# Two-layer transformer trunk: mixed attention, memory attention, gated feed-forward, norms

A Trainium2 kernel in Tile, and a series of changes to it. Each change is traced through the code, then its result is given.

Each layer adds attention to the residual rows `res` and then runs `ffn`, which builds the hidden units in eleven steps of 256 and keeps each in two `hslot` tiles whose tags cycle through `raw`, `whi`, `wlo` and `hx`. Operands are split into a high and a low F32R part, so `mm3` forms a product from three TensorE matmuls into a PSUM bank that VectorE adds to `res`. While a unit is built, the generator `down_chunks` multiplies an earlier part by its down weights, row by row. The last part is done row by row in the order of `LAST`, where `f` finishes and normalises a row, `d` resumes the pending generator and `e` starts the next layer's projection. Tile orders reads and writes by the traced code, and a tile waits at its first write until a slot of its tag is free.

## The inputs

The reference program's inputs, by name, type and shape:

~~~text
x: float32 [1, 512, 1024]
mem: float32 [1, 256, 1024]
rel_bias: float32 [32, 12]
norm_mix: float32 [2, 1024]
norm_ffn: float32 [2, 1024]
norm_mem: float32 [2, 1024]
w_mem_kv: float32 [2, 1024, 512]
w_out: float32 [2, 1024, 1024]
ffn_gate: float32 [2, 1024, 2816]
ffn_up: float32 [2, 1024, 2816]
ffn_down: float32 [2, 2816, 1024]
nsa_w_in: float32 [1, 1024, 1828]
nsa_gate_b: float32 [1, 36]
nsa_cmp_pos_k: float32 [1, 32, 64]
nsa_cmp_pos_v: float32 [1, 32, 64]
nsa_cmp_k_w1: float32 [1, 2048, 256]
nsa_cmp_k_b1: float32 [1, 256]
nsa_cmp_k_w2: float32 [1, 256, 64]
nsa_cmp_k_b2: float32 [1, 64]
nsa_cmp_v_w1: float32 [1, 2048, 256]
nsa_cmp_v_b1: float32 [1, 256]
nsa_cmp_v_w2: float32 [1, 256, 64]
nsa_cmp_v_b2: float32 [1, 64]
dsa_w_in: float32 [1, 1024, 712]
dsa_q_norm: float32 [1, 256]
dsa_kv_norm: float32 [1, 128]
dsa_w_q_up: float32 [1, 256, 768]
dsa_w_uk: float32 [1, 128, 12, 64]
dsa_w_uv: float32 [1, 128, 12, 64]
dsa_w_q_idx: float32 [1, 256, 512]
dsa_kidx_norm: float32 [1, 64]
norm_final: float32 [1024]
~~~

## The kernel

This version passes the check below. Parts that the changes do not touch are left out, as marked.

~~~python
import math
from contextlib import ExitStack
import concourse.bass as bass
import concourse.tile as tile
from concourse import mybir
from concourse._compat import with_exitstack
F32 = mybir.dt.float32
F32R = mybir.dt.float32r
AF = mybir.ActivationFunctionType
OP = mybir.AluOpType
AX = mybir.AxisListType
PSUM = bass.MemoryType.PSUM
T, D, NT, KD = 512, 1024, 4, 8
H, DH, NMEM, MEML = 12, 64, 4, 256
DFF = 2816
NEG = -1e30
EPS = 1e-6
NB, MAXD, EXACT = 32, 2048, 16
RW = 640
SW = 512
CW = 912
NCMP, CL, CS, CHID = 31, 32, 16, 256
TOPK = 128
WB0 = 3
WBH0 = 2
WBF = 3
CHUNK = (2, 5, 3, 4)
CHUNKE = (5, 3)
LAST = "f0 f1 d2 d3 f2 e0 f3 e1 e2 e3"
RQ = 6
WB1 = 2
EH = 6
WE = 6
PTM = 100000
SBE = 2
PTE = 2
TKO = (1,2,3)
# ... lines 38 to 41 left out
OT = 2
BANKS = dict(s=2, t=3, o=2, f=1)
ORD0 = "kmwsmcmxqdmygrezfv"
CBD = 0
MSB0 = 3
ORDH = ("a2","3","","4b5","","","c","","","","","")
PP0 = ("s","t","oo","fot","st")
PH0 = ("s","t","o","f","st")
PF = ("sst","","","t","t","o","f")
LAG = 3
SP1 = False
RL = 3
# ... lines 54 to 57 left out
QMO = 0
PT = ("st","t","","fst","o")
MSP = ((0,0),(0,0))
XSP = (1,1)
MWK = ((0,0),(0,1))
PQE = (0,0,1,0,1,1)
PRE_ = (0,0,0,1)
SPL = ()
PPQ = (0,)
PPK = (0,1,2)
PRB = 1
NPL = ()
OTP = 0
UNITS = 1
RAB = 0
ORDL = "tvtvtvtvtmtmtmtmhuhuhuhuhuhuhuhuhhtttt"
NSP = (0,1)
# ... lines 75 to 80 left out
def buckets():
    out = []
    for d in range(T):
        if d < EXACT:
            out.append(d)
        else:
            out.append(min(NB - 1, EXACT + int(math.log(d / EXACT) / math.log(MAXD / EXACT) * (NB - EXACT))))
    return out
def _pool(tc, **k):
    return tc.tile_pool(**({} if 'space' in k else dict(reuse_waits='tile')), **k)
@with_exitstack
def tile_trunk(ctx: ExitStack, tc: tile.TileContext, A, out):
# ... lines 93 to 98 left out
    WP = {}
    def weights(wb, rb=2, over=False):
# ... lines 101 to 106 left out
        WP.update(es=es, w=wb, r=rb, p=es.enter_context(tc.tile_pool(name=nm("wp"), bufs=1, side="right", reuse_waits="tile")))
    HS = {}
    def hslots(fp, order):
        HS.update(fp=fp, order=order, n=0)
    def hslot(dt=F32R):
        tag = HS["order"][HS["n"] % len(HS["order"])]
        HS["n"] += 1
        where = HS["fp"] if tag == "hx" else WP["h"]
        return where.tile([128, 1024], dt, name=nm("hh"), tag=tag, bufs=2)
    class Two:
        def __init__(self, a, b):
            self.t = a, b
        def __getitem__(self, at):
            p, k, n = at
            if isinstance(k, slice):
                return self.t[k.start // 4][p, 0:k.stop - k.start, n]
            return self.t[k // 4][p, k % 4, n]
    class Lent:
        def __init__(self, own, lent):
            self.own, self.lent = own, lent
        def tile(self, shape, dt, name=None, tag=None, bufs=1):
            if tag in self.lent:
                if isinstance(self.lent[tag], list):
                    self.lent[tag].append(self.lent[tag].pop(0))
                    where, tag, bufs = self.lent[tag][-1]
                else:
                    where, tag, bufs = self.lent[tag]
                return where.tile(shape, dt, name=name, tag=tag, bufs=bufs)
            return self.own.tile(shape, dt, name=name, tag=tag, bufs=bufs)
    def nm(s):
        uid[0] += 1
        return f"{s}_{uid[0]}"
    def f(ap):
        return ap.bitcast(F32)
    def small(shape, tag, bufs=4):
        return const.tile(shape, F32, name=nm(tag), tag=tag, bufs=bufs)
    ident = const.tile([128, 128], F32, name="ident")
    pool.iota(ident, pattern=[[1, 128]], base=0, channel_multiplier=-1, allow_small_or_imprecise_dtypes=True)
    dve.tensor_scalar(ident, ident, 0.0, None, op0=OP.is_equal)
    mhalf = const.tile([128, 4], F32, name="mhalf")
    pool.memset(mhalf, -0.5)
    row31 = const.tile([128, 1], F32, name="row31")
# ... lines 149 to 151 left out
    PS = {}
    psum = ctx.enter_context(tc.tile_pool(name="psum", bufs=1, space=PSUM))
    def bank(role):
        tags = PS[role]
        PS[role] = tags[1:] + tags[:1]
        return psum.tile([128, 512], F32, name=nm(role), tag=tags[0], bufs=BANKS[tags[0]])
    def phase(s, t, o, f, x, X="", Z=""):
        PS.update(s=s, t=t, o=o, f=f, x=x, X=X, Z=Z)
    def bcast_rows(src, n, dst):
        dma(dst, bass.AP(tensor=src.tensor, offset=src.offset, ap=[[0, dst.shape[0]], [1, n]]))
    def gain(src, where, bufs=1):
        g = where.tile([128, D], F32, name=nm("g"), tag="g", bufs=bufs)
        bcast_rows(src, D, g)
        return g
    def row_rstd(src, scr):
        ss = small([128, 1], "ss")
        act.activation(scr, src, AF.Square, accum_out=ss)
        r = small([128, 1], "rstd")
        pool.tensor_scalar(r, ss, 1.0 / D, EPS, op0=OP.mult, op1=OP.add)
        pool.tensor_tensor(r, r, mhalf[:, 0:1], op=OP.pow)
        return r
    def norm_steps(g, np_, use, by_pool, use_half=None):
        part = {}
        def pre(t):
            sq = np_.tile([128, 512], F32, name=nm("sq"), tag="sq", bufs=1)
            s0 = small([128, 1], "ss0")
            act.activation(sq, res[t][:, 0:512], AF.Square, accum_out=s0)
            part[t] = small([128, 1], "ss1")
            pool.tensor_scalar(part[t], s0, 1.0, D * EPS, op0=OP.mult, op1=OP.add)
        def after(t):
            xn = np_.tile([128, D], F32, name=nm("xn"), tag="xn", bufs=2)
            s1 = small([128, 1], "ss2")
            act.activation(xn[:, 512:1024], res[t][:, 512:1024], AF.Square, accum_out=s1)
            r = small([128, 1], "rstd")
            pool.tensor_scalar(r, s1, part[t], 1.0 / D, op0=OP.add, op1=OP.mult)
            pool.tensor_tensor(r, r, mhalf[:, 0:1], op=OP.pow)
            for j in range(2):
                scale_half(res[t], r, g, xn, j, by_pool[j])
                if use_half:
                    use_half(t, xn, j)
            if use:
                use(t, xn)
        return pre, after
    def scale_half(src, r, g, dst, j, by_pool):
        c = slice(j * 512, (j + 1) * 512)
        if by_pool:
            pool.tensor_scalar(dst[:, c], src[:, c], r, 0.0, op0=OP.mult, op1=OP.add)
            pool.tensor_mul(dst[:, c], dst[:, c], g[:, c])
        else:
            dve.scalar_tensor_tensor(dst[:, c], src[:, c], r, g[:, c], op0=OP.mult, op1=OP.mult)
    def scale_row(src, r, g, dst, by_pool=(0, 0)):
        for j in range(2):
            scale_half(src, r, g, dst, j, by_pool[j])
    def split(src, hi, lo):
        act.copy(hi, src)
        dve.tensor_sub(lo, src, f(hi))
    def to_T(src, hi, lo, t):
        for k0 in (0, 4):
            p = bank("x")
            for k in range(4):
                pe.transpose(p[:, k * 128:(k + 1) * 128], src[:, (k0 + k) * 128:(k0 + k + 1) * 128], ident)
            q = slice(t * 128, (t + 1) * 128)
            split(p.rearrange("p (k q) -> p k q", k=4), hi[:, k0:k0 + 4, q], lo[:, k0:k0 + 4, q])
    def split_pool(src, hi, lo):
        pool.tensor_scalar(hi, src, 1.0, 0.0, op0=OP.mult, op1=OP.add)
        pool.tensor_sub(lo, src, f(hi))
    def split_ap(src, hi, lo):
        act.copy(hi, src)
        pool.tensor_sub(lo, src, f(hi))
    ENG = split, split_ap, split_pool
    def wpieces(rv, by_col, eng=split):
# ... lines 223 to 229 left out
        for ca, cb in cuts:
            v = rv[:, ca, cb]
            m = v.shape[1] * v.shape[2]
            hi, lo = [WP["p"].tile([128, 1024], F32R, name=nm(x), tag=x, bufs=WP["w"])
# ... lines 234 to 238 left out
    def wraw(n, where=None):
        assert n <= 1024
        if where is not None:
            return rq(where)
        return WP["p"].tile([128, 1024], F32, name=nm("raw"), tag="raw", bufs=WP["r"])
    def rq(fp, dt=F32):
        return fp.tile([128, 1024], dt, name=nm("rq"), tag="rq", bufs=RQ)
    def wsplit(src, by_col, where=None, eng=split):
        a, b = src.shape[1], src.shape[2]
        rv = wraw(a * b, where)[:, :a * b].rearrange("p (a b) -> p a b", b=b)
        dma(rv, src)
        return wpieces(rv, by_col, eng)
    def mm3(o, ah, al, bh, bl, start, stop):
        pe.matmul(o, ah, bh, start=start, stop=False)
        pe.matmul(o, ah, bl, start=False, stop=False)
        pe.matmul(o, al, bh, start=False, stop=stop)
    def proj_T(xh, xl, nk, W, n, evac, N=512, tag="f", eng=split, where=None):
        step = min(512, 1024 // nk // 128 * 128)
        for c0 in range(0, n, step):
            cn = min(step, n - c0)
            ws = wsplit(W[:, c0:c0 + cn].rearrange("(k p) c -> p k c", p=128), True, where, eng=eng)
            for m, (wh, wl) in enumerate(ws):
# ... lines 261 to 263 left out
                evac(c0 // 128 + m, o)
    def proj_tok(xh, xl, nk, load, n, evac, step, nt=NT, tag="f"):
        ks = []
        for k0 in range(0, nk, step):
            ks += [(wh[:, j, :], wl[:, j, :]) for wh, wl in load(k0, min(step, nk - k0)) for j in range(wh.shape[1])]
        for t in range(nt):
# ... lines 270 to 273 left out
            evac(t, o)
    def rows(W, where=None, eng=split):
        return lambda k0, kn: wsplit(W[k0 * 128:(k0 + kn) * 128, :].rearrange("(k p) c -> p k c", p=128), False,
                                     where, eng=eng)
    def stack_hl(p, scale, dsts):
        a, b = dsts
        act.activation(a[0:64], p[0:64], AF.Copy, scale=scale)
        dve.scalar_tensor_tensor(a[64:128], p[0:64], scale, f(a[0:64]), op0=OP.mult, op1=OP.subtract)
        act.activation(b[64:128], p[64:128], AF.Copy, scale=scale)
        dve.scalar_tensor_tensor(b[0:64], p[64:128], scale, f(b[64:128]), op0=OP.mult, op1=OP.subtract)
    def dup_hl(p, hi, lo):
        for s in (slice(0, 64), slice(64, 128)):
            act.copy(hi[s], p)
            dve.tensor_sub(lo[s], p, f(hi[s]))
    scrd = dram.tile([H, RW], F32, name="relrow")
    skd = dram.tile([H, 128, SW], F32, name="relskew")
    def build_rows(rp):
        rb = rp.tile([NB, H], F32, name="rb")
        dma(rb, A["rel_bias"])
        bk = rp.tile([NB, T], F32, name="bk")
# ... lines 294 to 303 left out
        pc = rp.tile([NB, 1], F32, name="pc")
# ... lines 305 to 308 left out
        row = rp.tile([H, RW], F32, name="row")
# ... lines 310 to 312 left out
    def build_skew():
        a = scrd[:]
        dma(skd, bass.AP(tensor=a.tensor, offset=a.offset + 127, ap=[[RW, H], [-1, 128], [1, SW]]))
    def skew(dst, h, n, a=0):
        dma(dst, skd[h, :, a:a + n])
    def mem_kv(i, xm, rs, wk, kv, mt, f32=False, where=None, inplace=False):
        kmh, kml, vm = kv
        g = gain(A["norm_mem"][i], wk)
        for t in range(2):
            xn = xm[t] if inplace else wk.tile([128, D], F32, name=nm("xn"), tag="xn", bufs=2)
            scale_row(xm[t], rs[t], g, xn, MSP[i])
            to_T(xn, mt[0], mt[1], t)
        W = A["w_mem_kv"][i]
        def ek(m, p):
            for s in range(2):
                dup_hl(p[s * 64:(s + 1) * 64], kmh[:, 2 * m + s, :], kml[:, 2 * m + s, :])
        proj_T(mt[0], mt[1], KD, W[:, 0:256], 256, ek, N=MEML, eng=ENG[MWK[i][0]], where=where)
        def ev(t, p):
            v = p.rearrange("p (h d) -> p h d", h=NMEM)
            if f32:
                act.copy(vm[:, t], v)
                return
            act.copy(vm[t][:, :, 0:64], v)
            dve.tensor_sub(vm[t][:, :, 64:128], v, f(vm[t][:, :, 0:64]))
        proj_tok(mt[0], mt[1], KD, rows(W[:, 256:512], where, ENG[MWK[i][1]]), 256, ev, 4, nt=2)
    def o_evac(o, odd, st, work, dsth, dstl, n, bufs=1):
        s = slice(64, 128) if odd else slice(0, 64)
        if not odd:
            st["tmp"] = work.tile([128, n], F32, name=nm("otmp"), tag="otmp", bufs=bufs)
            st["cf"] = work.tile([128, n], F32, name=nm("ocat"), tag="ocat", bufs=bufs)
# ... lines 343 to 346 left out
    def pt_piece(work, blocks, bufs, by_pool=False, wide=4):
# ... lines 348 to 352 left out
        hi = work.tile([128, w], F32R, name=nm("pth"), tag="pth", bufs=bufs)
        lo = work.tile([128, w], F32R, name=nm("ptl"), tag="ptl", bufs=bufs)
        if by_pool:
            c = work.tile([128, 512], F32, name=nm("ptf"), tag="ptf", bufs=1)
# ... lines 357 to 361 left out
    def av(o, v, pth, ptl, start, stop):
        if start:
            pe.matmul(o, v, pth, start=True, stop=False)
        pe.matmul(o[0:64], v[:, 0:64], ptl, start=False, stop=False)
        if not start:
            pe.matmul(o, v, pth, start=False, stop=stop)
    def pt_f32(work, blocks, bufs, wide):
# ... lines 369 to 372 left out
        c = work.tile([128, 128 * wide], F32, name=nm("ptf"), tag="ptf", bufs=bufs)
# ... lines 374 to 376 left out
    PTC = [0]
    def mem_attend(qm, kv, work, dst, f32=False):
        kmh, kml, vm = kv
        for pr in range(2):
            for hp in range(2):
                P = []
                for j in range(2):
# ... lines 384 to 395 left out
                    e = work.tile([128, 512], F32, name=nm("msb"), tag="msb", bufs=4 if f32 else MSB0)
# ... lines 397 to 427 left out
    def head_attend(nb, pr, q, kh, kl, v, M, fac, neg, identr, o, started, work, sbb, ptb, wide=4, rows_=None):
# ... lines 429 to 433 left out
        E = {}
        for br in range(nb):
            sb = work.tile([128, w[0] + w[1]], F32, name=nm("sb"), tag=f"sb{pr}", bufs=sbb)
            E[0, br], E[1, br] = sb[:, :w[0]], sb[:, w[0]:]
        for j in range(2):
# ... lines 439 to 445 left out
            for brs, rh, rl in groups:
# ... lines 447 to 456 left out
                if neg is not None and i in NPL:
                    Mi = work.tile([128, n], F32, name=nm("Mn"), tag=f"mn{i}", bufs=2)
# ... lines 459 to 494 left out
    def out_units(stage, W, cat, mcat, res, eng=split_pool, pre=None, after=None, between=None, catA=None, where=None):
        def load(half):
            ws = []
            for k in stage[::2]:
                src = W[k * 128:(k + 2) * 128, half * 512:(half + 1) * 512]
                ws += wsplit(src.rearrange("(k p) c -> p k c", p=128), False, eng=eng)
            return [(wh[:, j, :], wl[:, j, :]) for wh, wl in ws for j in range(wh.shape[1])]
        def one(half, t, ks):
# ... lines 503 to 509 left out
            if where:
                c = where.tile([128, 512], F32, name=nm("rad"), tag="rad", bufs=RAB)
# ... lines 512 to 530 left out
    def ctile(fp, tag):
        return fp.tile([128, 512], F32, name=nm(tag), tag=tag, bufs=1)
    def dtile(fp, tag, dt=F32):
        return fp.tile([128, 2048], dt, name=nm(tag), tag=tag, bufs=1)
    def x_halves(fp):
        fh, fl, th, tl = [big.tile([128, 4, 4, 256], F32R, name=nm("X" + n), tag=n) for n in ("fh", "fl", "xh", "xl")]
        X = dict(B11=fh[:, 0:2], B21=fh[:, 2:4], B22=fl[:, 0:2], B12=fl[:, 2:4], T1=th[:, 0:2], T3=th[:, 2:4],
                 T2=tl[:, 0:2], T4=tl[:, 2:4])
        X["dhi"] = fl[:, 2:4].rearrange("p a k q -> p (a k q)")
        F_ = {}
        def use(t, xn):
            if not F_:
                for tag, names in (("dlo", ("B11", "B21")), ("draw", ("B12", "B22"))):
# ... lines 544 to 566 left out
    def gu_load(i, fp, c):
        R = []
# ... lines 569 to 576 left out
    def piece(src, pair=None):
        hi, lo = pair or [WP["p"].tile([128, 1024], F32R, name=nm(x), tag=x, bufs=WP["w"]) for x in ("whi", "wlo")]
        hi, lo = [x.rearrange("p (m k c) -> p m k c", m=2, k=4) for x in (hi, lo)]
        split(src, hi, lo)
        return hi, lo
    def prod(o, w, x, first):
        xh, xl = x[:, 0], x[:, 1]
        for m in range(2):
            oc = o[:, m * 256:(m + 1) * 256]
            for k in range(4):
                a, b = w[0][:, m, k], w[1][:, m, k]
                pe.matmul(oc, a, xh[:, k], start=first and m == 0 and k == 0, stop=False, skip_group_check=True)
                pe.matmul(oc, a, xl[:, k], start=False, stop=False, skip_group_check=True)
                pe.matmul(oc, b, xh[:, k], start=False, stop=m == 1 and k == 3, skip_group_check=True)
    G, U = slice(0, 256), slice(256, 512)
    def hid(m, half, o, d, sign, hh, hl):
        act.activation(d[:, G], o[:, G], AF.Silu, scale=sign)
        if sign > 0:
            dve.tensor_mul(d[:, U], o[:, U], d[:, G])
        else:
            dve.scalar_tensor_tensor(d[:, U], o[:, U], -1.0, d[:, G], op0=OP.mult, op1=OP.mult)
        q = slice(m * 512 + half * 256, m * 512 + half * 256 + 256)
        split(d[:, U], hh[:, q], hl[:, q])
    def gu_plain(fp, R, X, hh, hl):
        w = [piece(r) for r in R[:3]]
        w.append(piece(R[3], [rq(fp, F32R) for _ in range(2)]))
        for half in range(2):
            for m in range(2):
                o = bank("X")
                for j in range(2):
                    prod(o, w[2 * m + j], X[f"B{j + 1}{half + 1}"], j == 0)
                hid(m, half, o, ctile(fp, ("c22", "c21")[m]), 1.0, hh, hl)
                yield
    def gu_unit(fp, R, X, hh, hl):
        A11, A12, A21, A22 = R
        xb = bank("X")
        prod(xb, piece(A11), X["B11"], True)
        c1 = fp.tile([128, 1024], F32, name=nm("c1"), tag="c1", bufs=1)
        c11, c12 = c1[:, :512], c1[:, 512:]
        act.copy(c11, xb)
        yield 1
        z = bank("Z")
        prod(z, piece(A12), X["B21"], True)
        dve.tensor_add(c11, z, c11)
        hid(0, 0, c11, c11, 1.0, hh, hl)
        yield 2
        s1 = fp.tile([128, 2, 4, 128], F32, name=nm("S"), tag="S", bufs=1)
        dve.tensor_add(s1, A21, A22)
        dve.tensor_add(A21, A11, A21)
        dve.tensor_add(A11, s1, A11)
        prod(xb, piece(A11), X["T2"], False)
        act.copy(c12, xb)
        yield 6
        z = bank("Z")
        prod(z, piece(s1), X["T1"], True)
        c22 = ctile(fp, "c22")
        act.copy(c22, z)
        dve.tensor_add(A12, A11, A12)
        yield 5
        prod(xb, piece(A21), X["T3"], False)
        dve.tensor_add(c22, xb, c22)
        hid(1, 1, c22, c22, -1.0, hh, hl)
        yield 7
        prod(z, piece(A12), X["B22"], False)
        dve.tensor_add(c12, z, c12)
        hid(0, 1, c12, c12, 1.0, hh, hl)
        yield 3
        prod(xb, piece(A22), X["T4"], False)
        hid(1, 0, xb, ctile(fp, "c21"), -1.0, hh, hl)
        yield 4
    def tiles_of(hs):
        return [[x[j][:, m * 512:(m + 1) * 512] for x in hs for m in range(2)] for j in range(2)]
    def down_w(i, fp, a, b, half, his, los):
        src = A["ffn_down"][i][a * 256:b * 256, half * 512:(half + 1) * 512]
        raw = dtile(fp, "draw")
        dma(raw[:, :(b - a) * 1024].rearrange("p (k c) -> p k c", c=512), src.rearrange("(k p) c -> p k c", p=128))
        for j in range(b - a):
            split(raw[:, j * 1024:(j + 1) * 1024], his[j], los[j])
        return [(his[k // 2][:, k % 2 * 512:(k % 2 + 1) * 512], los[k // 2][:, k % 2 * 512:(k % 2 + 1) * 512])
                for k in range(2 * (b - a))]
    def down_mm(t, half, ks, hh, hl, res):
        s, cs = slice(t * 128, (t + 1) * 128), slice(half * 512, (half + 1) * 512)
        p = bank("s")
        for k, (wh, wl) in enumerate(ks):
            mm3(p, hh[k][:, s], hl[k][:, s], wh, wl, k == 0, k == len(ks) - 1)
        dve.tensor_add(res[t][:, cs], p, res[t][:, cs])
    def halves_of(x):
        return [x[:, j * 1024:(j + 1) * 1024] for j in range(2)]
    def down_chunks(i, fp, a, b, half, hs, X, res, order=(2, 3, 0, 1)):
        ks = down_w(i, fp, a, b, half, halves_of(X["dhi"]), halves_of(dtile(fp, "dlo", F32R)))
        yield
        hh, hl = tiles_of(hs)
        for t in order:
            down_mm(t, half, ks, hh, hl, res)
            yield
    def ffn(i, fp, gu0, X, res, fin, early=None, other=None, mt=None):
        parts = [(0, 1), (1, 3), (3, 5), (5, 7), (7, 9), (9, 11)]
        part_of = {c: pi for pi, (a, b) in enumerate(parts) for c in range(a, b)}
        hs = {}
        for c in range(parts[-1][1]):
            hs[c] = hslot(), hslot()
            R = gu_load(i, fp, c) if c else gu0[0]
            if c == 0:
                drain(gu_plain(fp, R, X, *hs[c]))
                X["sums"]()
                continue
            if c == 2 and other:
                other()
            pi = part_of[c]
            a, b = parts[pi - 1] if pi > 1 else parts[0]
            half = c - parts[pi][0]
            end = c == parts[-1][1] - 1
            chunks = down_chunks(i, fp, a, b, half, [hs[k] for k in range(a, b)], X, res,
                                 (0, 1, 2, 3) if end else (2, 3, 0, 1))
            for step in gu_unit(fp, R, X, *hs[c]):
                if step == 1 or step in (CHUNKE if end else CHUNK):
                    next(chunks)
            if not end:
                drain(chunks)
        a, b = parts[-1]
        both = [down_w(i, fp, a, b, 0, *[[rq(fp, F32R) for _ in range(2)] for _ in range(2)]),
                down_w(i, fp, a, b, 1, *[halves_of(X[n].rearrange("p a k q -> p (a k q)")) for n in ("B21", "B11")])]
        hh, hl = tiles_of([hs[c] for c in range(a, b)])
        pre, after = fin()
        each = early(fp) if early else lambda t: None
        for step in LAST.split():
            t = int(step[1])
            if step[0] == "d":
                next(chunks)
            elif step[0] == "e":
                each(t)
            else:
                for half in range(2):
                    down_mm(t, half, both[half], hh, hl, res)
                    (after if half else pre)(t)
    def norm_to(g, hi, lo, np_):
        return norm_steps(g, np_, lambda t, xn: to_T(xn, hi, lo, t), NSP)
    def drain(g):
        for _ in g:
            pass
    rs_slot = big.tile([128, NT, D], F32, name="res", tag="res")
    res = [rs_slot[:, t, :] for t in range(NT)]
    kvd = [dram.tile([128, n], F32, name=f"kv1{j}") for j, n in enumerate((1024, 1024, 512))]
    with ExitStack() as L0:
# ... lines 721 to 724 left out
        qs = {h: lp.tile([128, T], F32R, name=f"qs{h}") for h in range(4)}
        mcat = [lp.tile([128, 2, T], F32R, name=f"mcat{x}") for x in range(2)]
        vc4 = lp.tile([128, 2, 4, 128], F32R, name="vc4")
        kcdh = lp.tile([128, 2, 32], F32R, name="kcdh")
        kcdl = lp.tile([128, 2, 32], F32R, name="kcdl")
        gates = lp.tile([128, NT, 36], F32, name="gates")
        C = lp.tile([128, 3, NT, 4, 32], F32, name="C")
        pool.memset(C, NEG)
        xh = big.tile([128, KD, T], F32R, name="xh0", tag="xh")
        xl = big.tile([128, KD, T], F32R, name="xl0", tag="xl")
        def p_q(m):
            proj_T(xh, xl, KD, W0[:, m * 128:(m + 1) * 128], 128,
                   lambda _, p: stack_hl(p, 0.125, [qs[2 * m], qs[2 * m + 1]]), eng=ENG[PQE[m]])
        with ExitStack() as MA:
            mp = MA.enter_context(_pool(tc, name="ma", bufs=1))
            kv0 = [mp.tile([128, NMEM, MEML], F32R, name=n) for n in ("kmh", "kml")]
            kv0.append([mp.tile([128, NMEM, 128], F32R, name=f"vm{t}") for t in range(2)])
            with _pool(tc, name="st", bufs=1) as sp:
                xm, rs = [], []
                for t in range(2):
                    x = sp.tile([128, D], F32, name=f"memx{t}")
                    dma(x, A["mem"][0, t * 128:(t + 1) * 128, :])
                    xm.append(x)
                for t in range(2):
                    scr = sp.tile([128, D], F32, name=nm("xn"), tag="xn", bufs=2)
                    rs.append(row_rstd(xm[t], scr))
                slot = big.tile([128, 4096], F32R, name="mt0", tag="fh")
# ... lines 752 to 756 left out
                for t in range(NT):
                    xn = sp.tile([128, D], F32, name=nm("xn"), tag="xn", bufs=2)
# ... lines 759 to 762 left out
            qm = [mq.tile([128, T], F32R, name=f"qm{h}") for h in range(NMEM)]
            ep = mq
            posk = {}
            for b in range(2):
                s = "kv"[b]
                pr = ep.tile([16, 128], F32, name=f"posr{s}")
# ... lines 769 to 771 left out
                posk[b] = ep.tile([128, 16], F32, name=f"pos{s}")
                dve.tensor_copy(posk[b], p[:, :16])
            RT = [ep.tile([128, 8, 2, 32], F32, name=nm("RT")) for b in range(2)]
# ... lines 775 to 787 left out
            slot = big.tile([128, 4, NT, 2, 128], F32R, name="kd0", tag="fh")
            kdh = [slot[:, g] for g in range(2)]
            kdl = [slot[:, 2 + g] for g in range(2)]
            slot = big.tile([128, 4096], F32R, name="vp0", tag="fl")
            vst = slot[:, 0:2048].rearrange("p (a k d) -> p a k d", a=4, k=NT)
            pch = slot[:, 2048:3584].rearrange("p (a q) -> p a q", a=3)
            def e_k(br):
                def ev(m, p):
                    for g in range(2):
                        dup_hl(p[g * 64:(g + 1) * 64, :].rearrange("p (k n) -> p k n", n=128),
                               kdh[g][:, :, br, :], kdl[g][:, :, br, :])
                return ev
            def p_ks():
                proj_T(xh, xl, KD, W0[:, 1024:1152], 128, e_k(0), eng=ENG[PRE_[2]])
            def p_kw():
                proj_T(xh, xl, KD, W0[:, 1280:1408], 128, e_k(1), eng=ENG[PRE_[3]])
            gb = ep.tile([128, 36], F32, name="gb")
            bcast_rows(A["nsa_gate_b"][0], 36, gb)
            def e_vg(t, p):
                v = p[:, 0:256].rearrange("p (a d) -> p a d", d=64)
                act.copy(vst[:, :, t, 0:64], v)
                dve.tensor_sub(vst[:, :, t, 64:128], v, f(vst[:, :, t, 0:64]))
                dve.tensor_add(gates[:, t, :], p[:, 256:292], gb)
            def w_vg(k0, kn):
                rv = wraw(kn * 292)[:, :kn * 292].rearrange("p (k c) -> p k c", k=kn)
                wv = W0[k0 * 128:(k0 + kn) * 128, :].rearrange("(k p) c -> p k c", p=128)
                dma(rv[:, :, 0:128], wv[:, :, 1152:1280])
                dma(rv[:, :, 128:292], wv[:, :, 1408:1572])
                return wpieces(rv, False)
            def vg():
                proj_tok(xh, xl, KD, w_vg, 292, e_vg, 3)
                act.activation(gates, gates, AF.Exp, scale=-1.0)
                dve.tensor_scalar(gates, gates, 1.0, None, op0=OP.add)
                dve.reciprocal(gates, gates)
            h1s, b1s, w2s, b2s = {}, {}, {}, {}
            for b in range(2):
                s = "kv"[b]
                b1s[b] = ep.tile([128, 2], F32, name=f"b1{s}")
                dma(b1s[b], A[f"nsa_cmp_{s}_b1"][0].rearrange("(a p) -> p a", p=128))
                w2 = ep.tile([128, 2, 64], F32, name=nm("w2"), tag="w2", bufs=1)
                dma(w2, A[f"nsa_cmp_{s}_w2"][0].rearrange("(a p) c -> p a c", p=128))
                w2s[b] = [ep.tile([128, 2, 2, 64], F32R, name=nm("w2x")) for _ in range(2)]
                split_pool(w2[:, :, None, :].to_broadcast([128, 2, 2, 64]), *w2s[b])
            b2k = ep.tile([128, 1], F32, name="b2k")
            for r in range(2):
                dma(b2k[r * 64:(r + 1) * 64, :], A["nsa_cmp_k_b2"][0].rearrange("(p a) -> p a", a=1))
            b2v = ep.tile([32, 64], F32, name="b2v")
# ... lines 835 to 838 left out
            def compress1(b):
                bkh[b] = ep.tile([128, 16, 62], F32R, name=nm("bkh"), tag="bkh", bufs=1)
                bkl[b] = ep.tile([128, 16, 62], F32R, name=nm("bkl"), tag="bkl", bufs=1)
                for jj in range(2):
                    js = slice(jj * 8, (jj + 1) * 8)
                    bk = ep.tile([128, 8, 62], F32, name=nm("bk"), tag="bkf", bufs=1)
# ... lines 845 to 849 left out
                for j0 in range(0, 16, 4):
                    for jj, (wh, wl) in enumerate(wsplit(W1[:, j0:j0 + 4, :], False)):
                        for j in range(4):
                            J = j0 + jj * 4 + j
                            mm3(p[:62, :256], bkh[b][:, J, :], bkl[b][:, J, :], wh[:, j, :], wl[:, j, :],
                                J == 0, J == 15)
                h1s[b] = ep.tile([62, 256], F32, name=nm("h1"))
                act.copy(h1s[b], p[:62, :256])
            def compress2():
                gs = []
                for b in range(2):
                    gf = ep.tile([128, 2, 62], F32, name=nm("gf"), tag="gf", bufs=1)
                    gh = ep.tile([128, 2, 62], F32R, name=nm("gh"))
                    gl = ep.tile([128, 2, 62], F32R, name=nm("gl"))
# ... lines 864 to 871 left out
            def compress3(b, gh, gl):
                w2h, w2l = w2s[b]
                p3 = bank("t")
                if b == 0:
# ... lines 876 to 878 left out
                    kcf = ep.tile([128, 2, NCMP], F32, name="kcf")
                    act.activation(kcf, p3[:, :62].rearrange("p (g n) -> p g n", g=2), AF.Identity, bias=b2k)
                    split(kcf, kcdh[:, :, :NCMP], kcdl[:, :, :NCMP])
                else:
# ... lines 883 to 887 left out
                    vcf = ep.tile([32, 2, 64], F32, name="vcf")
                    dve.tensor_add(vcf[:NCMP], p3[:NCMP, :128].rearrange("p (g d) -> p g d", g=2),
                                   b2v[:NCMP, None, :].to_broadcast([NCMP, 2, 64]))
                    vcs = ep.tile([32, 2, 128], F32R, name="vcs")
# ... lines 892 to 897 left out
            def cbias(c):
                for h in range(4 * c, 4 * c + 4):
                    M = lp.tile([128, T], F32, name=nm("M"), tag="M", bufs=2)
# ... lines 901 to 916 left out
        qs.update({h: lq.tile([128, T], F32R, name=f"qs{h}") for h in range(4, H)})
        pcl = lq.tile([128, 3, T], F32R, name="pcl")
        catA = [lq.tile([128, 2, T], F32R, name=f"catA{x}") for x in range(2)]
        weights(WBH0)
        phase(*PH0)
        def cmp_quad(c):
# ... lines 923 to 931 left out
            sc = lq.tile([128, 16, 32], F32, name=nm("sc"), tag="sc", bufs=2)
# ... lines 933 to 951 left out
        def steps1(o):
            for step in o:
                if step in "abc":
                    cmp_quad("abc".index(step))
                else:
                    p_q(int(step))
        cat = None
        with _pool(tc, name="work0", bufs=1) as work:
# ... lines 960 to 962 left out
            for h in range(H):
                g = h // 6
                steps1(ORDH[h])
                if h == 4:
                    cat = [big.tile([128, KD, T], F32R, name=f"cat0{x}", tag=n) for x, n in enumerate(("xh", "xl"))]
# ... lines 968 to 970 left out
                M = lp.tile([128, T], F32, name=nm("M"), tag="M", bufs=2)
# ... lines 972 to 978 left out
                    def fac(sm):
                        dve.reciprocal(sm, sm)
                        dve.tensor_mul(sm, sm, gates[:, 2 * pr:2 * pr + 2, h * 3 + 1:h * 3 + 3])
                        return sm
# ... lines 983 to 990 left out
    wi = keep.tile([128, NT, 8], F32, name="wi")
    sco = {1: keep.tile([128, 256], F32, name="sco1")}
    with ExitStack() as F:
        ng = F.enter_context(_pool(tc, name="npf0", bufs=1))
        ip = F.enter_context(_pool(tc, name="inp", bufs=1))
        fp = F.enter_context(_pool(tc, name="ffn0", bufs=1))
        np_ = Lent(ng, dict(xn=(fp, "hx", 2), sq=(fp, "S", 1)))
        hslots(fp, ("raw", "raw", "whi", "whi", "wlo", "wlo", "hx", "hx"))
        gu0 = []
        def before_ffn():
            weights(WBF, over=True)
            gu0.append(gu_load(0, fp, 0))
        X, to_X = x_halves(fp)
        phase(*PL0)
        drain(out_units(STL0, A["w_out"][0], cat, None, res, split,
                        *norm_steps(gain(A["norm_ffn"][0], np_), np_, to_X, NSP), before_ffn))
        phase(*PF)
        LA = {}
        def fin():
            LA["x"] = [big.tile([128, KD, T], F32R, name=f"x1{n}", tag=n) for n in ("xh", "xl")]
            nl = Lent(ng, dict(xn=[(fp, "S", 1), (fp, "c1", 1)], sq=(fp, "c21", 1)))
            return norm_to(gain(A["norm_mix"][1], ng), *LA["x"], nl)
        def in_proj(fp):
            phase(*PT)
            xh, xl = LA["x"]
            lat = {}
            def latents():
                if not lat:
                    b = big.tile([128, 4096], F32R, name="s1fl", tag="fl")
                    cq = [b[:, j * 1024:(j + 1) * 1024].rearrange("p (a q) -> p a q", a=2) for j in range(2)]
                    lat["lat"] = LA["lat"] = (*cq, *[b[:, 2048 + j * T:2048 + (j + 1) * T] for j in range(4)])
                return lat["lat"]
            cn2, gq, rl2 = [ip.tile([128, n], F32, name=f"in1{x}", tag=x) for n, x in ((1024, "a"), (1024, "b"), (512, "c"))]
# ... lines 1024 to 1052 left out
            def scores(i, by_pool, where=None):
                kih, kil = latents()[4:]
                n = (i + 1) * 128
                for h in range(8):
# ... lines 1057 to 1059 left out
                    pe.matmul(o, q, kil[:, :n], start=False, stop=True)
                    if where is None:
                        rl = rl2[:, h % 2 * 256:(h % 2 + 1) * 256]
                    else:
                        rl = where.tile([128, T], F32, name=nm("rl"), tag="rl", bufs=RL)
                    act.activation(rl[:, :n], o, AF.Relu)
                    w = wi[:, i, h:h + 1]
                    if by_pool:
                        d = sco[i] if h == 0 else rl[:, :n]
                        pool.tensor_scalar(d, rl[:, :n], w, 0.0, op0=OP.mult, op1=OP.add)
                        if h:
                            pool.tensor_add(sco[i], sco[i], rl[:, :n])
                    elif h == 0:
                        dve.tensor_scalar(sco[i], rl[:, :n], w, None, op0=OP.mult)
                    else:
# ... lines 1075 to 1078 left out
            ks, wq = [], []
            def in_weights():
                for k0 in (0, 4):
                    raw = dtile(fp, "draw")[:, :1824].rearrange("p (k c) -> p k c", c=456)
                    dma(raw, W1_[k0 * 128:(k0 + 4) * 128, 0:456].rearrange("(k p) c -> p k c", p=128))
                    for k in (0, 2):
                        if k0 + k < 6:
                            pair = [WP["p"].tile([128, 1024], F32R, name=nm(x), tag=x, bufs=WP["w"])
                                    for x in ("whi", "wlo")]
                        else:
                            pair = [hslot() for _ in range(2)]
                        pair = [x[:, :912].rearrange("p (k c) -> p k c", c=456) for x in pair]
                        split(raw[:, k:k + 2, :], *pair)
                        ks.extend((pair[0][:, j, :], pair[1][:, j, :]) for j in range(2))
                raw = rq(fp)
                dma(raw.rearrange("p (a c) -> p a c", a=2), A["dsa_w_q_idx"][0].rearrange("(a p) c -> p a c", p=128))
                wq.extend(hslot().rearrange("p (a c) -> p a c", a=2) for _ in range(2))
                split(raw.rearrange("p (a c) -> p a c", a=2), *wq)
            def q_half(u):
                if not qi:
                    hl_ = big.tile([128, 8, T], F32R, name="qi", tag="fh")
                    qi.extend(hl_[:, h, :] for h in range(8))
                cqh, cql = latents()[:2]
                s = slice(u * 256, (u + 1) * 256)
                for m in range(4):
                    o = bank("f")[:, :256]
                    c = slice(m * 128, (m + 1) * 128)
                    for k in range(2):
                        mm3(o, wq[0][:, k, c], wq[1][:, k, c], cqh[:, k, s], cql[:, k, s], k == 0, k == 1)
                    stack_hl(o, 1.0, [q[:, s] for q in qi[2 * m:2 * m + 2]])
            def each(t):
                s = slice(t * 128, (t + 1) * 128)
                if not ks:
                    in_weights()
                o = bank("f")[:, :456]
                for k, (wh, wl) in enumerate(ks):
                    mm3(o, xh[:, k, s], xl[:, k, s], wh, wl, k == 0, k == KD - 1)
                e_in(t, o)
                if t % 2:
                    q_half(t // 2)
                if t == 1:
                    scores(1, SP1)
            return each
        def mem_kv1():
            kp = [ip.tile([128, NMEM, MEML], F32R, name=f"km1{n}", tag=n) for n in "ab"]
            kp.append(ip.tile([128, 2, NMEM, 64], F32, name="vm1", tag="c"))
            xm = [rq(fp) for _ in range(2)]
            for t in range(2):
                dma(xm[t], A["mem"][0, t * 128:(t + 1) * 128])
            rs = [row_rstd(xm[t], fp.tile([128, 1024], F32, name=nm("S"), tag="S", bufs=1)) for t in range(2)]
            mem_kv(1, xm, rs, ng, kp, mt, True, fp, True)
            for d, x in zip(kvd[:2], kp):
                dma(d, f(x.rearrange("p a b -> p (a b)")))
            dma(kvd[2], kp[2].rearrange("p t h d -> p (t h d)"))
        mt = [Two(*[hslot().rearrange("p (k q) -> p k q", k=4) for _ in range(2)]) for _ in range(2)]
        ffn(0, fp, gu0, X, res, fin, in_proj, mem_kv1)
    with ExitStack() as L1:
# ... lines 1136 to 1140 left out
        identr = lp.tile([128, 128], F32R, name="identr")
        dve.tensor_copy(identr, ident)
        neg = [None] + [lp.tile([128, (i + 1) * 128], F32R, name=f"neg{i}") for i in range(1, NT)]
        with ExitStack() as EARLY:
            ep = EARLY.enter_context(tc.tile_pool(name="early1", bufs=1, side="right", reuse_waits="tile"))
            qm = [ep.tile([128, T], F32R, name=f"qm1{h}") for h in range(NMEM)]
            sco.update({i: ep.tile([128, (i + 1) * 128], F32, name=f"sco{i}") for i in (2, 3)})
            IDX = ExitStack()
            ep = IDX.enter_context(tc.tile_pool(name="idx", bufs=1, side="right", reuse_waits="tile"))
# ... lines 1150 to 1157 left out
            def values():
# ... lines 1159 to 1161 left out
                for t in range(NT):
                    q = slice(t * 128, (t + 1) * 128)
                    for a in range(2):
# ... lines 1165 to 1169 left out
                        else:
                            c = WE_.tile([128, 384], F32, name=nm("vf"), tag="vf", bufs=1)
# ... lines 1172 to 1175 left out
            def mem_q(k):
                if k == QMO:
                    proj_T(xh, xl, KD, W1_[:, 456:712], 256, lambda m, p: stack_hl(p, 0.125, qm[2 * m:2 * m + 2]))
# ... lines 1179 to 1184 left out
            a = big.tile([128, 4096], F32R, name="s1fh", tag="fh")
            vhl_ = [a[:, t * 768:(t + 1) * 768].rearrange("p (h d) -> p h d", h=6) for t in range(NT)]
            vst = [lp.tile([128, 6, 64], F32, name=f"vst{t}") for t in range(NT)]
            cat = [big.tile([128, KD, T], F32R, name=f"cat1{x}", tag=n) for x, n in enumerate(("xh", "xl"))]
# ... lines 1189 to 1193 left out
            WE_ = L1.enter_context(_pool(tc, name="worke", bufs=1))
            work = EARLY.enter_context(tc.tile_pool(name="mwork1", bufs=1, side="right", reuse_waits="tile"))
            heads = {}
            def prep(m):
                w = WE_
                q2 = [w.tile([128, T], F32R, name=nm("q2"), tag="q2", bufs=WE) for _ in range(2)]
                def evac(_, p):
                    if m not in PPQ:
                        return stack_hl(p, 0.125, q2)
                    c = w.tile([128, T], F32, name=nm("prf"), tag="prf", bufs=PRB)
# ... lines 1204 to 1209 left out
                kh = [w.tile([128, NT, 1, 128], F32R, name=nm("k2h"), tag="k2h", bufs=WE) for _ in range(2)]
                kl = [w.tile([128, NT, 1, 128], F32R, name=nm("k2l"), tag="k2l", bufs=WE) for _ in range(2)]
# ... lines 1212 to 1214 left out
                wh = w.tile([128, 2, 2, 64], F32R, name=nm("ukh"), tag="ukh", bufs=1)
                wl = w.tile([128, 2, 2, 64], F32R, name=nm("ukl"), tag="ukl", bufs=1)
                split_pool(wd, wh, wl)
                for s in range(2):
# ... lines 1219 to 1222 left out
                    if m in PPK:
                        c = w.tile([128, T], F32, name=nm("prf"), tag="prf", bufs=PRB)
# ... lines 1225 to 1231 left out
            def fac(sm):
                dve.reciprocal(sm, sm)
                return sm
            st = [None, None]
            st2 = [{}, {}]
            def part(h, pr, w, sbb, ptb, ot, wide=4):
# ... lines 1238 to 1240 left out
                M = WE_.tile([128, T], F32, name=nm("M"), tag="M", bufs=2)[:, :n]
# ... lines 1242 to 1255 left out
            def early():
                for m in range(EH // 2):
                    prep(m)
                    yield
                    for h in (2 * m, 2 * m + 1):
                        part(h, 0, WE_, SBE, PTE, 1, 3)
                        yield
            def select():
                for i in TKO:
                    yield from topk(i)
# ... lines 1266 to 1288 left out
    with ExitStack() as F:
        ng = F.enter_context(_pool(tc, name="npf1", bufs=1))
        fp = F.enter_context(_pool(tc, name="ffn1", bufs=1))
        np_ = Lent(ng, dict(xn=(fp, "hx", 2), sq=(fp, "S", 1)))
        hslots(fp, ("raw", "raw", "whi", "whi", "wlo", "wlo", "hx", "hx"))
        gu0 = []
        def before_ffn():
            weights(WBF, over=True)
            gu0.append(gu_load(1, fp, 0))
        X, to_X = x_halves(fp)
        phase(*PL1)
        drain(out_units(STL1, A["w_out"][1], cat, None, res, split,
                        *norm_steps(gain(A["norm_ffn"][1], np_), np_, to_X, NSP), before_ffn))
        phase(*PF)
        gfin = gain(A["norm_final"], np_)
        def out_half(t, xn, j):
            c = slice(j * 512, (j + 1) * 512)
            dma(out[0, t * 128:(t + 1) * 128, c], xn[:, c])
        ffn(1, fp, gu0, X, res,
            lambda: norm_steps(gfin, Lent(ng, dict(xn=[(fp, "S", 1), (fp, "c1", 1)], sq=(fp, "c21", 1))), None,
                               (0, 0), out_half))
    WP["es"].close()
_INS = ['x', 'mem', 'rel_bias', 'norm_mix', 'norm_ffn', 'norm_mem', 'w_mem_kv', 'w_out', 'ffn_gate', 'ffn_up',
        'ffn_down', 'nsa_w_in', 'nsa_gate_b', 'nsa_cmp_pos_k', 'nsa_cmp_pos_v', 'nsa_cmp_k_w1', 'nsa_cmp_k_b1',
        'nsa_cmp_k_w2', 'nsa_cmp_k_b2', 'nsa_cmp_v_w1', 'nsa_cmp_v_b1', 'nsa_cmp_v_w2', 'nsa_cmp_v_b2', 'dsa_w_in',
        'dsa_q_norm', 'dsa_kv_norm', 'dsa_w_q_up', 'dsa_w_uk', 'dsa_w_uv', 'dsa_w_q_idx', 'dsa_kidx_norm',
        'norm_final']
def kernel(**inputs):
# ... lines 1317 to 1323 left out
    for name in _INS:
        a = _np.ascontiguousarray(inputs[name])
        arrays[f"in_{name}_dram"] = a
        aps[name] = nc.dram_tensor(f"in_{name}_dram", a.shape, _mybir.dt.from_np(a.dtype), kind="ExternalInput").ap()
    o = nc.dram_tensor("out_0_dram", (1, T, D), _mybir.dt.float32, kind="ExternalOutput").ap()
# ... lines 1329 to 1333 left out
~~~

## The check

Each version is built for the chip and then run in the instruction-level simulator with its race detector on. The run must end, and the outputs must be finite and agree with the reference within bounds. A version can fail by a data race (a PSUM bank conflict among them), a semaphore race, a deadlock, NaN or inf, wrong values, a read of memory that it has not written, or a refusal by the build. The simulator fills memory that was never written with NaN and refuses most reads of bytes that still belong to an earlier tile. Tile gives a tile its slot at its first write; tiles of one tag take their slots in the order in which the code first writes them, while other ready work may be reordered; a deadlock over slots is found when the kernel is built.

## Change 1, to the kernel above

~~~diff
--- before.py
+++ after.py
@@ -1305,8 +1305,7 @@
             c = slice(j * 512, (j + 1) * 512)
             dma(out[0, t * 128:(t + 1) * 128, c], xn[:, c])
         ffn(1, fp, gu0, X, res,
-            lambda: norm_steps(gfin, Lent(ng, dict(xn=[(fp, "S", 1), (fp, "c1", 1)], sq=(fp, "c21", 1))), None,
-                               (0, 0), out_half))
+            lambda: norm_steps(gfin, np_, None, (0, 0), out_half))
     WP["es"].close()
 _INS = ['x', 'mem', 'rel_bias', 'norm_mix', 'norm_ffn', 'norm_mem', 'w_mem_kv', 'w_out', 'ffn_gate', 'ffn_up',
         'ffn_down', 'nsa_w_in', 'nsa_gate_b', 'nsa_cmp_pos_k', 'nsa_cmp_pos_v', 'nsa_cmp_k_w1', 'nsa_cmp_k_b1',
~~~

The second layer's `ffn` now runs its final norm through `np_`, so `xn` lives in tag `hx` and `sq` in tag `S`, in place of a separate `Lent` over `S`, `c1` and `c21`. Two things are to be checked: whether steps `d2` and `d3` can finish reading `hs[7]` without waiting on the `xn` tiles of `f0` and `f1`, and whether `S` is free when `sq` is written.

The second layer calls `hslots` afresh, so `hs[7]` takes calls 14 and 15, the two `hx` entries of the order, and fills both slots of that tag. `LAST` runs `f0 f1 d2 d3`, so the `act.activation` that first writes `xn` in `after(0)` must wait until the matmuls of `d2` and `d3` have read `hs[7]`. Those steps need the weights in `X["dhi"]` and `dlo`, loaded at step 1 of unit 10, and one bank of role `s` each. That role's tags are `sst`, with two and three slots, and each earlier bank is emptied by `dve.tensor_add(res[t][:, cs], p, res[t][:, cs])`, which touches no `xn`. `d2` and `d3` therefore run past the waiting norm work, and both `hx` slots come free.

Tag `S` has one slot, last held by `s1` of unit 10. Its last readers are `dve.tensor_add(A11, s1, A11)` and the `split` in `piece(s1)`, both ahead of the row steps. `sq` fills half of that slot, is written by one activation and is never read, so the four `sq` tiles follow one another.

Verdict: it passes the check.

Result: the version passed the check.

## Change 2, on top of change 1

~~~diff
--- before.py
+++ after.py
@@ -666,7 +666,7 @@
         ks = down_w(i, fp, a, b, half, halves_of(X["dhi"]), halves_of(dtile(fp, "dlo", F32R)))
         yield
         hh, hl = tiles_of(hs)
-        for t in order:
+        for t in (2, 3, 0, 1):
             down_mm(t, half, ks, hh, hl, res)
             yield
     def ffn(i, fp, gu0, X, res, fin, early=None, other=None, mt=None):
~~~

`down_chunks` now walks the rows as `(2, 3, 0, 1)` on every call and no longer uses its `order` argument. Two things are to be checked: whether every non-final chunk still adds each of the four rows once, and whether `res[0]` and `res[1]` hold every chunk's contribution when the norm of `f0` and `f1` reads them.

For units 1 to 9 the caller passes `(2, 3, 0, 1)`, which is what the loop now names. Steps 2, 5, 3 and 4 of `CHUNK` take the four rows in turn and `drain(chunks)` ends the generator, so each row is added once and nothing changes there.

For unit 10 the caller passes `(0, 1, 2, 3)`, and that value is now ignored. `gu_unit` yields 1, 2, 6, 5, 7, 3, 4. The generator is resumed at 1 for `down_w`, at 5 for row 2 and at 3 for row 3, and it is not drained. Rows 0 and 1 stay pending, and they are what `d2` and `d3` now produce. `LAST` starts with `f0 f1`, so `after(0)` and `after(1)` read `res[0]` and `res[1]` before the adds from `hs[7]` and `hs[8]`, which cover columns 512 to 1023. Tile keeps those reads ahead of the later writes, as traced.

In the second layer `out_half` sends these `xn` rows out, so output rows 0 to 255 lack 512 hidden units' share in their upper columns, and their `rstd` is wrong as well.

Verdict: it gives wrong values.

Result: the version gave wrong values.

~~~text
output 0 (1, 512, 1024): relative error 4.881e-01 (under 2e-2 is asked for); farthest at (0, 171, 902): 4.3529157638549805 for -13.972402572631836
~~~

## Change 3, on top of change 1

~~~diff
--- before.py
+++ after.py
@@ -126,11 +126,7 @@
             self.own, self.lent = own, lent
         def tile(self, shape, dt, name=None, tag=None, bufs=1):
             if tag in self.lent:
-                if isinstance(self.lent[tag], list):
-                    self.lent[tag].append(self.lent[tag].pop(0))
-                    where, tag, bufs = self.lent[tag][-1]
-                else:
-                    where, tag, bufs = self.lent[tag]
+                where, tag, bufs = self.lent[tag]
                 return where.tile(shape, dt, name=name, tag=tag, bufs=bufs)
             return self.own.tile(shape, dt, name=name, tag=tag, bufs=bufs)
     def nm(s):
@@ -605,14 +601,13 @@
                 o = bank("X")
                 for j in range(2):
                     prod(o, w[2 * m + j], X[f"B{j + 1}{half + 1}"], j == 0)
-                hid(m, half, o, ctile(fp, ("c22", "c21")[m]), 1.0, hh, hl)
+                hid(m, half, o, ctile(fp, ("c11", "c21")[m]), 1.0, hh, hl)
                 yield
     def gu_unit(fp, R, X, hh, hl):
         A11, A12, A21, A22 = R
         xb = bank("X")
         prod(xb, piece(A11), X["B11"], True)
-        c1 = fp.tile([128, 1024], F32, name=nm("c1"), tag="c1", bufs=1)
-        c11, c12 = c1[:, :512], c1[:, 512:]
+        c11 = ctile(fp, "c11")
         act.copy(c11, xb)
         yield 1
         z = bank("Z")
@@ -625,6 +620,7 @@
         dve.tensor_add(A21, A11, A21)
         dve.tensor_add(A11, s1, A11)
         prod(xb, piece(A11), X["T2"], False)
+        c12 = ctile(fp, "c12")
         act.copy(c12, xb)
         yield 6
         z = bank("Z")
@@ -1008,7 +1004,7 @@
         LA = {}
         def fin():
             LA["x"] = [big.tile([128, KD, T], F32R, name=f"x1{n}", tag=n) for n in ("xh", "xl")]
-            nl = Lent(ng, dict(xn=[(fp, "S", 1), (fp, "c1", 1)], sq=(fp, "c21", 1)))
+            nl = Lent(ng, dict(xn=(WP["h"], "wlo", 2), sq=(fp, "c12", 1)))
             return norm_to(gain(A["norm_mix"][1], ng), *LA["x"], nl)
         def in_proj(fp):
             phase(*PT)
@@ -1076,24 +1072,23 @@
                 pool.affine_select(out=sco[i][:, i * 128:n], in_=sco[i][:, i * 128:n], pattern=[[-1, 128]],
                                    compare_op=OP.is_ge, fill=NEG, base=0, channel_multiplier=1)
             LA["scores"] = scores
-            ks, wq = [], []
-            def in_weights():
-                for k0 in (0, 4):
-                    raw = dtile(fp, "draw")[:, :1824].rearrange("p (k c) -> p k c", c=456)
-                    dma(raw, W1_[k0 * 128:(k0 + 4) * 128, 0:456].rearrange("(k p) c -> p k c", p=128))
-                    for k in (0, 2):
-                        if k0 + k < 6:
-                            pair = [WP["p"].tile([128, 1024], F32R, name=nm(x), tag=x, bufs=WP["w"])
-                                    for x in ("whi", "wlo")]
-                        else:
-                            pair = [hslot() for _ in range(2)]
-                        pair = [x[:, :912].rearrange("p (k c) -> p k c", c=456) for x in pair]
-                        split(raw[:, k:k + 2, :], *pair)
-                        ks.extend((pair[0][:, j, :], pair[1][:, j, :]) for j in range(2))
-                raw = rq(fp)
-                dma(raw.rearrange("p (a c) -> p a c", a=2), A["dsa_w_q_idx"][0].rearrange("(a p) c -> p a c", p=128))
-                wq.extend(hslot().rearrange("p (a c) -> p a c", a=2) for _ in range(2))
-                split(raw.rearrange("p (a c) -> p a c", a=2), *wq)
+            ks = []
+            for k0 in (0, 4):
+                raw = dtile(fp, "draw")[:, :1824].rearrange("p (k c) -> p k c", c=456)
+                dma(raw, W1_[k0 * 128:(k0 + 4) * 128, 0:456].rearrange("(k p) c -> p k c", p=128))
+                for k in (0, 2):
+                    if k0 + k < 6:
+                        pair = [WP["p"].tile([128, 1024], F32R, name=nm(x), tag=x, bufs=WP["w"]) for x in ("whi", "wlo")]
+                    else:
+                        pair = [WP["h"].tile([128, 1024], F32R, name=nm("w3"), tag="whi", bufs=2) for _ in range(2)]
+                    pair = [x[:, :912].rearrange("p (k c) -> p k c", c=456) for x in pair]
+                    split(raw[:, k:k + 2, :], *pair)
+                    ks += [(pair[0][:, j, :], pair[1][:, j, :]) for j in range(2)]
+            raw = rq(fp)
+            dma(raw.rearrange("p (a c) -> p a c", a=2), A["dsa_w_q_idx"][0].rearrange("(a p) c -> p a c", p=128))
+            wq = [x.rearrange("p (a c) -> p a c", a=2)
+                  for x in (rq(fp, F32R), fp.tile([128, 1024], F32R, name=nm("S"), tag="S", bufs=1))]
+            split(raw.rearrange("p (a c) -> p a c", a=2), *wq)
             def q_half(u):
                 if not qi:
                     hl_ = big.tile([128, 8, T], F32R, name="qi", tag="fh")
@@ -1108,8 +1103,6 @@
                     stack_hl(o, 1.0, [q[:, s] for q in qi[2 * m:2 * m + 2]])
             def each(t):
                 s = slice(t * 128, (t + 1) * 128)
-                if not ks:
-                    in_weights()
                 o = bank("f")[:, :456]
                 for k, (wh, wl) in enumerate(ks):
                     mm3(o, xh[:, k, s], xl[:, k, s], wh, wl, k == 0, k == KD - 1)
~~~

`c1` becomes `c11` and `c12`, the first layer's `xn` and `sq` move to `wlo` and `c12`, and the in-projection weights load when `in_proj` is called. Two things are to be checked: whether `d2` and `d3` can finish reading the old `whi` and `wlo` tiles without waiting on the new ones, and whether `wq` in `rq` and `S` stays intact until the last `q_half`.

In the first layer `mt` takes four `hslot` calls, so `hs[7]` fills both `whi` slots and `hs[8]` both `wlo` slots of `WP["h"]`. The `w3` pair and the first two `xn` wait for them, and the last readers are `d2` and `d3`. After `phase(*PT)` role `s` alternates the tags `s` and `t`: `f0` and `f1` take two of each, `d2` takes `s` and `d3` takes `t`. Those banks are emptied by the `dve.tensor_add` into `res`, and `to_T` uses role `x`, tag `o`. `e0`, which reads `w3` and `xh`, stands behind `d3`, so `d2` and `d3` wait on no new tile.

`both[0]` holds four `rq` tiles, and `raw` and `wq[0]` make six, which is `RQ`. `gu_load` has made its last call. `wq[1]` takes `S` after `s1` of unit 10, and the norm's tiles now go to `wlo` and `c12`, so no norm tile waits for a slot that `wq` holds until `q_half(1)`. The three pairs from `WP["p"]` match `WBF`, and `c11` with `c12` take the 4 KiB that `c1` took.

Verdict: it passes the check.

Result: the version passed the check.

## Change 4, on top of change 1

~~~diff
--- before.py
+++ after.py
@@ -685,30 +685,25 @@
             pi = part_of[c]
             a, b = parts[pi - 1] if pi > 1 else parts[0]
             half = c - parts[pi][0]
-            end = c == parts[-1][1] - 1
-            chunks = down_chunks(i, fp, a, b, half, [hs[k] for k in range(a, b)], X, res,
-                                 (0, 1, 2, 3) if end else (2, 3, 0, 1))
+            chunks = down_chunks(i, fp, a, b, half, [hs[k] for k in range(a, b)], X, res)
             for step in gu_unit(fp, R, X, *hs[c]):
-                if step == 1 or step in (CHUNKE if end else CHUNK):
+                if step == 1 or step in CHUNK:
                     next(chunks)
-            if not end:
-                drain(chunks)
+            drain(chunks)
         a, b = parts[-1]
         both = [down_w(i, fp, a, b, 0, *[[rq(fp, F32R) for _ in range(2)] for _ in range(2)]),
-                down_w(i, fp, a, b, 1, *[halves_of(X[n].rearrange("p a k q -> p (a k q)")) for n in ("B21", "B11")])]
+                down_w(i, fp, a, b, 1, halves_of(X["dhi"]), halves_of(dtile(fp, "dlo", F32R)))]
         hh, hl = tiles_of([hs[c] for c in range(a, b)])
         pre, after = fin()
         each = early(fp) if early else lambda t: None
-        for step in LAST.split():
-            t = int(step[1])
-            if step[0] == "d":
-                next(chunks)
-            elif step[0] == "e":
-                each(t)
-            else:
-                for half in range(2):
-                    down_mm(t, half, both[half], hh, hl, res)
-                    (after if half else pre)(t)
+        for t in range(NT):
+            for half in range(2):
+                down_mm(t, half, both[half], hh, hl, res)
+                (after if half else pre)(t)
+            if t >= LAG:
+                each(t - LAG)
+        for t in range(NT - LAG, NT):
+            each(t)
     def norm_to(g, hi, lo, np_):
         return norm_steps(g, np_, lambda t, xn: to_T(xn, hi, lo, t), NSP)
     def drain(g):
~~~

Every chunk generator is now drained inside its unit, the last part's second-half weights go to `X["dhi"]` and `dlo`, and a plain row loop with `LAG` replaces `LAST`. Two things are to be checked: whether all chunk reads of `X["dhi"]` and `dlo` precede their rewrite, and whether `latents` takes tag `fl` only after `down_mm` has finished with `X["dhi"]`.

In unit 10 the generator is resumed at step 1 for `down_w` and at steps 2, 5, 3 and 4 for rows 2, 3, 0 and 1, the default `order`; `drain(chunks)` then ends it. All four `down_mm` calls that read `X["dhi"]` and `dlo` are thus traced before `both` is built. `X["dhi"]` is a slice of a live tile, so its rewrite waits for those reads; `dlo` has one slot, so the new tile waits for the old one's release. Besides those weights, the waited-for matmuls need only `hs[7]`, `hs[8]` and role `s` banks. Every row also has its chunk share before its norm.

`LAG` is 3, so the row loop finishes `f0` to `f3` and only then calls `each(0)`; the second loop calls `each` for 1, 2 and 3. The printed callers of `latents`, `q_half` and `scores`, first run under `each`, and its tile takes tag `fl`, the slot that holds `X["dhi"]`. The four `down_mm(t, 1, ...)` reads stand earlier in the code and depend on nothing that `each` makes, so they finish and the slot is released. `in_weights` likewise finds the `whi` and `wlo` tiles of `hs[7]` and `hs[8]` already read.

Verdict: it passes the check.

Result: the version passed the check.

## Change 5, on top of change 4

~~~diff
--- before.py
+++ after.py
@@ -685,14 +685,17 @@
             pi = part_of[c]
             a, b = parts[pi - 1] if pi > 1 else parts[0]
             half = c - parts[pi][0]
-            chunks = down_chunks(i, fp, a, b, half, [hs[k] for k in range(a, b)], X, res)
+            end = c == parts[-1][1] - 1
+            chunks = down_chunks(i, fp, a, b, half, [hs[k] for k in range(a, b)], X, res,
+                                 (0, 1, 2, 3) if end else (2, 3, 0, 1))
             for step in gu_unit(fp, R, X, *hs[c]):
-                if step == 1 or step in CHUNK:
+                if step == 1 or step in (CHUNKE if end else CHUNK):
                     next(chunks)
-            drain(chunks)
+            if not end:
+                drain(chunks)
         a, b = parts[-1]
         both = [down_w(i, fp, a, b, 0, *[[rq(fp, F32R) for _ in range(2)] for _ in range(2)]),
-                down_w(i, fp, a, b, 1, halves_of(X["dhi"]), halves_of(dtile(fp, "dlo", F32R)))]
+                down_w(i, fp, a, b, 1, *[halves_of(X[n].rearrange("p a k q -> p (a k q)")) for n in ("B21", "B11")])]
         hh, hl = tiles_of([hs[c] for c in range(a, b)])
         pre, after = fin()
         each = early(fp) if early else lambda t: None
@@ -1003,7 +1006,7 @@
         LA = {}
         def fin():
             LA["x"] = [big.tile([128, KD, T], F32R, name=f"x1{n}", tag=n) for n in ("xh", "xl")]
-            nl = Lent(ng, dict(xn=[(fp, "S", 1), (fp, "c1", 1)], sq=(fp, "c21", 1)))
+            nl = Lent(ng, dict(xn=(WP["h"], "wlo", 2), sq=(fp, "c12", 1)))
             return norm_to(gain(A["norm_mix"][1], ng), *LA["x"], nl)
         def in_proj(fp):
             phase(*PT)
@@ -1300,7 +1303,8 @@
             c = slice(j * 512, (j + 1) * 512)
             dma(out[0, t * 128:(t + 1) * 128, c], xn[:, c])
         ffn(1, fp, gu0, X, res,
-            lambda: norm_steps(gfin, np_, None, (0, 0), out_half))
+            lambda: norm_steps(gfin, Lent(ng, dict(xn=[(fp, "S", 1), (fp, "c1", 1)], sq=(fp, "c21", 1))), None,
+                               (0, 0), out_half))
     WP["es"].close()
 _INS = ['x', 'mem', 'rel_bias', 'norm_mix', 'norm_ffn', 'norm_mem', 'w_mem_kv', 'w_out', 'ffn_gate', 'ffn_up',
         'ffn_down', 'nsa_w_in', 'nsa_gate_b', 'nsa_cmp_pos_k', 'nsa_cmp_pos_v', 'nsa_cmp_k_w1', 'nsa_cmp_k_b1',
~~~

The last unit again uses `CHUNKE` and skips `drain(chunks)`, second-half weights return to `B21` and `B11`, and the `xn` and `sq` tiles of both layers change tags. Two things are to be checked: whether every row of the last `down_chunks` generator is added to `res` before its norm, and whether the first layer's four `xn` tiles get `wlo` slots before `wq` does.

Unit 10 has `half` equal to 1 and `a, b` equal to 7 and 9. Its generator walks `(0, 1, 2, 3)`. `gu_unit` yields 1, 2, 6, 5, 7, 3, 4, and `next(chunks)` runs at 1, 5 and 3: once for `down_w`, once for row 0 and once for row 1. `end` skips `drain(chunks)`. In the version it starts from, the loop after it is `for t in range(NT)`, which holds no `next(chunks)`; `LAST`, whose `d2` and `d3` would resume the generator, is no longer read. Rows 2 and 3 of `hs[7]` and `hs[8]` are never multiplied by the second-half weights, so `res[2]` and `res[3]` miss 512 hidden units' share in columns 512 to 1023.

The four `xn` tiles are first written in `f0` to `f3`, and with `LAG` at 3 `each(0)` follows `f3`, so `wq` takes its `wlo` slots after all of them. Each `xn` is released once `to_T` has read it, and no circle forms.

The run therefore ends, in both layers with norms of rows 256 to 511 taken from an incomplete residual, and these rows reach the output.

Verdict: it gives wrong values.

Result: the version gave wrong values.

~~~text
output 0 (1, 512, 1024): relative error 4.565e-01 (under 2e-2 is asked for); farthest at (0, 450, 939): -12.378852844238281 for 7.9658427238464355
~~~
